# Two-layer transformer forward pass with gated linear and differential attention

A Trainium2 kernel in Tile, and a series of changes to it. Each change is traced through the code, then its result is given.

Most matrix products split each float32 operand into a high and a low float32r part, and `mm3` adds three matmuls per product in PSUM. The differential attention in `diff` is a software pipeline over 64 pairs of head and row tile: `step(i)` scores tile i, transposes and splits tile i - 1, multiplies finished pairs by the values, and prepares the projections of tiles i + 8 to i + 10. There the four compute engines run in the order in which the code issues their work, and semaphores placed from the recorded tile accesses order the engines against each other. The scores and the projections in `values` rotate through two "A" slots of PSUM, the other PSUM tiles of `diff` through four "B" slots, and many SBUF tiles through the tags "h", "w" and "raw". Values and attention results pass through the DRAM tiles `v_dram` and `o_dram`.

## The inputs

The reference program's inputs, by name, type and shape:

~~~text
x: float32 [1, 1024, 1024]
p: float32 [2, 1, 1024, 256]
norm_mix: float32 [2, 1024]
norm_ffn: float32 [2, 1024]
ffn_w_in: float32 [2, 1024, 5632]
ffn_w_out: float32 [2, 2816, 1024]
ple_norm: float32 [2, 1024]
ple_w_gate: float32 [2, 1024, 1024]
ple_w_proj: float32 [2, 256, 1024]
gla_w_in: float32 [1, 1024, 3104]
gla_w_gate_f: float32 [1, 16, 512]
gla_b_gate_f: float32 [1, 512]
gla_w_gate_b: float32 [1, 16, 512]
gla_b_gate_b: float32 [1, 512]
gla_g_out: float32 [1, 256]
gla_w_out: float32 [1, 1024, 1024]
diff_w_in: float32 [1, 1024, 3072]
diff_g_q: float32 [1, 2, 64]
diff_g_k: float32 [1, 2, 64]
diff_lam_q1: float32 [1, 64]
diff_lam_k1: float32 [1, 64]
diff_lam_q2: float32 [1, 64]
diff_lam_k2: float32 [1, 64]
diff_g_sub: float32 [1, 128]
diff_w_out: float32 [1, 1024, 1024]
ssd_w_in: float32 [0, 1024, 6208]
ssd_conv_w: float32 [0, 5, 4096]
ssd_conv_b: float32 [0, 4096]
ssd_dt_bias_f: float32 [0, 32]
ssd_a_log_f: float32 [0, 32]
ssd_dt_bias_b: float32 [0, 32]
ssd_a_log_b: float32 [0, 32]
ssd_d: float32 [0, 32]
ssd_g_norm: float32 [0, 2048]
ssd_w_out: float32 [0, 2048, 1024]
dil_w_in: float32 [0, 1024, 9216]
dil_g_q: float32 [0, 3, 64]
dil_g_k: float32 [0, 3, 64]
dil_w_out: float32 [0, 1024, 1024]
~~~

## The kernel

This version passes the check below. Parts that the changes do not touch are left out, as marked.

~~~python
import itertools
import math
from contextlib import ExitStack
import concourse.bass as bass
import concourse.tile as tile
from concourse import mybir
from concourse._compat import with_exitstack
F32 = mybir.dt.float32
F32R = mybir.dt.float32r
U32 = mybir.dt.uint32
AF = mybir.ActivationFunctionType
ALU = mybir.AluOpType
AX = mybir.AxisListType
PSUM = bass.MemoryType.PSUM
DRAM = bass.MemoryType.DRAM
P = 128
S = 1024
D = 1024
KT = D // P
NT = S // P
DFF = 2816
NJ = DFF // P
NG = NJ // 2
EPS = 1e-6
GH = 4
GDV = 256
CH = 64
NC = S // CH
TAU = 16.0
Q_SCALE = 128 ** -0.5
PACE = 3.1
DH = 8
LAMBDA_INIT = 0.8 - 0.6 * math.exp(-0.3)
ATT_SCALE = 64 ** -0.5
ALL = slice(None)
def f32(ap):
    return ap.bitcast(F32)
def sl(i, n=P):
    return slice(i * n, (i + 1) * n)
def both(pair, *idx):
    return pair[0][idx], pair[1][idx]
# ... lines 42 to 52 left out
):
# ... lines 54 to 56 left out
    const = ctx.enter_context(tc.tile_pool(name="const", bufs=1))
    praw = ctx.enter_context(tc.tile_pool(name="praw", bufs=4))
    pw = ctx.enter_context(tc.tile_pool(name="pw", bufs=6))
    ph = ctx.enter_context(tc.tile_pool(name="ph", bufs=8))
    tiny = ctx.enter_context(tc.tile_pool(name="tiny", bufs=4))
    psA = ctx.enter_context(tc.tile_pool(name="psA", bufs=2, space=PSUM))
    psB = ctx.enter_context(tc.tile_pool(name="psB", bufs=4, space=PSUM))
    dram = ctx.enter_context(tc.tile_pool(name="dram", bufs=1, space=DRAM))
    ident = const.tile([P, P], F32, name="ident")
    nc.sync.dma_start(ident, c_ident)
    identr = const.tile([P, P], F32R, name="identr")
    nc.vector.tensor_copy(identr, ident)
    mhalf = const.tile([P, 8], F32, name="mhalf")
    nc.vector.memset(mhalf, -0.5)
    def ptA(name):
        return psA.tile([P, 2, 512], F32, tag="A", name=name)
    def ptB(name):
        return psB.tile([P, 512], F32, tag="B", name=name)
    def ht(name, shape=None):
        return ph.tile([P] + (shape or [D]), F32, tag="h", name=name)
    def rawt(name, shape=None):
        return praw.tile([P] + (shape or [D]), F32, tag="raw", name=name)
    def open_pool(name, side="left"):
        return tc.alloc_tile_pool(name=name, bufs=1, side=side, reuse_waits="tile")
    def hi_lo(src, hi, lo, lo_eng=None):
        nc.scalar.copy(hi, src)
        (lo_eng or nc.vector).tensor_tensor(lo, src, f32(hi), ALU.subtract)
    def load_w(fill, shape, name, pool=None, tag="w", bufs=6, lo_eng=None):
        raw = rawt(name + "_raw", shape)
        for dst, src in fill(raw):
            nc.sync.dma_start(dst, src)
        hi = (pool or pw).tile([P] + shape, F32R, tag=tag, name=name + "_hi", bufs=bufs)
        lo = (pool or pw).tile([P] + shape, F32R, tag=tag, name=name + "_lo", bufs=bufs)
        hi_lo(raw, hi, lo, lo_eng or nc.gpsimd)
        return hi, lo
    def w_cols(w, k0, nk, c0, ncol):
        return w[k0 * P:(k0 + nk) * P, c0:c0 + ncol].rearrange("(k p) f -> p k f", p=P)
    def load_cols(w, k0, nk, c0, ncol, name):
        return load_w(lambda r: [(r, w_cols(w, k0, nk, c0, ncol))], [nk, ncol], name)
    def mm3(ps, lhs, rhs, start, stop):
        (lh, ll), (rh, rl) = lhs, rhs
        nc.tensor.matmul(ps, lh, rl, start=start, stop=False)
        nc.tensor.matmul(ps, ll, rh, start=False, stop=False)
        nc.tensor.matmul(ps, lh, rh, start=False, stop=stop)
    def rstd_of(ss, n, scale, name):
        r = tiny.tile([P, n], F32, tag=f"rstd{n}", name=name)
        nc.gpsimd.tensor_scalar(r, ss, scale, EPS, ALU.mult, ALU.add)
        nc.gpsimd.tensor_tensor(r, r, mhalf[:, :n], op=ALU.pow)
        return r
    def load_g(row, name):
        g = const.tile([P, D], F32, tag="grow", name=name)
        nc.sync.dma_start(g, row.partition_broadcast(P))
        return g
    def transpose_t(xn, hi, lo, name):
        for j in range(2):
            ps = ptB(f"{name}_tp{j}").rearrange("p (k t) -> p k t", t=P)
            for i in range(4):
                nc.tensor.transpose(ps[:, i, :], xn[:, sl(j * 4 + i)], ident)
            hi_lo(ps, hi[:, sl(j, 4), :], lo[:, sl(j, 4), :])
    def norm_t(h, g, hilo, name):
        xn = rawt(name + "_xn")
        ss = tiny.tile([P, 1], F32, tag="ss", name=name + "_ss")
        nc.scalar.activation(xn, h, AF.Square, accum_out=ss)
        r = rstd_of(ss, 1, 1.0 / D, name + "_r")
        nc.vector.scalar_tensor_tensor(xn, h, r, g, ALU.mult, ALU.mult)
        transpose_t(xn, hilo[0], hilo[1], name)
    def half_tiles(pool, half, name):
        return tuple(pool.tile([P, KT, 512], F32R, tag=f"x{half}{i}", name=f"{name}{half}{i}") for i in range(2))
    def hx_t(hx, t):
        return both(hx[t // 4], ALL, ALL, sl(t % 4))
    def hx_kt(hx, k, t):
        return both(hx[t // 4], ALL, k, sl(t % 4))
    def hx_k(hx, k, half):
        return both(hx[half], ALL, k)
    def dump(i, h):
        if dbg is not None:
            for t in range(NT):
                nc.sync.dma_start(dbg[i, sl(t), :], h[t])
    def gla(hx, hx_pool, norm_half):
        w_in, w_out = gla_w_in[0], gla_w_out[0]
        pool = open_pool("gla")
        mf = pool.tile([P, P], F32, name="mf")
        nc.sync.dma_start(mf, c_mask)
        reset = pool.tile([P, 512], F32, name="reset")
        nc.vector.memset(reset, 1.0)
        nc.vector.memset(reset.rearrange("p (c i) -> p c i", i=P)[:, :, 0:1], 0.0)
        scores = pool.tile([P, NT, P], F32, name="scores")
        ob = pool.tile([P, NT, GDV], F32, name="ob")
        wg = pool.tile([64, 512], F32, name="wg")
# ... lines 146 to 148 left out
        bg = const.tile([P, 2, GH], F32, name="bg")
        nc.sync.dma_start(bg[:, 0, :], gla_b_gate_f[0].rearrange("(h p) -> p h", p=P))
        nc.sync.dma_start(bg[:, 1, :], gla_b_gate_b[0].rearrange("(h p) -> p h", p=P))
        gout = pool.tile([P, GDV], F32, name="gout")
        nc.sync.dma_start(gout, gla_g_out[0].partition_broadcast(P))
        rs = const.tile([P, GH, NT], F32, name="rs")
        o_dram = dram.tile([S, D], F32, name="o_dram")
        r_dram = dram.tile([S, D], F32, name="r_dram")
        zT = pool.tile([64, S], F32, name="zT")
# ... lines 158 to 161 left out
        wz = tuple(pw.tile([P, KT, 64], F32R, tag="w", name=f"wz{i}") for i in range(2))
# ... lines 163 to 170 left out
        class W:
            def __init__(self, c0, ncol, name):
                self.c0, self.ncol, self.name = c0, ncol, name
                self.nk = 1024 // ncol
                self.raw, self.pair = {}, {}
            def load(self):
                for i in range(KT // self.nk):
                    self.raw[i] = rawt(f"{self.name}_raw{i}", [self.nk, self.ncol])
                    nc.sync.dma_start(self.raw[i], w_cols(w_in, i * self.nk, self.nk, self.c0, self.ncol))
            def split(self, i):
                pair = tuple(pw.tile([P, self.nk, self.ncol], F32R, tag="w", name=f"{self.name}_{i}{j}") for j in range(2))
                raw = self.raw.pop(i)
                nc.scalar.copy(pair[0], raw)
                for c in (sl(0, self.nk // 2), sl(1, self.nk // 2)):
                    nc.gpsimd.tensor_tensor(pair[1][:, c], raw[:, c], f32(pair[0][:, c]), ALU.subtract)
                self.pair[i] = pair
            def parts(self):
                return range(KT // self.nk)
            def at(self, k):
                return both(self.pair[k // self.nk], ALL, k % self.nk)
        def trans_proj(w, dst, key, nm):
            t = ht(nm + "T", [2, 512])
            dst[key] = t.rearrange("p a b -> p (a b)")
            ps = ptA(nm + "ps")
            for half in range(2):
                for k in range(KT):
                    mm3(ps[:, half, :], w.at(k), hx_k(hx, k, half), k == 0, k == KT - 1)
                    yield 0.65
            nc.scalar.copy(t, ps)
        def tok_proj(w, emit, nm):
            for g in range(NT - 2, -1, -2):
                ps = ptA(nm + f"ps{g}").rearrange("p a (b f) -> p (a b) f", f=GDV)
                for i in (1, 0):
                    for k in range(KT):
                        mm3(ps[:, i, :], hx_kt(hx, k, g + i), w.at(k), k == 0, k == KT - 1)
                        if k % 2:
                            yield 0.65
                emit(g, ps[:, 0:2, :])
        def v_out(h):
            def emit(t, ps):
                v = pool.tile([P, 2, GDV], F32, tag="v", name=f"v{h}_{t}", bufs=7)
                nc.scalar.copy(v, ps)
                vt[h, t], vt[h, t + 1] = v[:, 0, :], v[:, 1, :]
            return emit
        def r_out(h):
            def emit(t, ps):
                r = pool.tile([P, 2, GDV], F32, tag="r", name=f"r{h}_{t}", bufs=2)
                nc.scalar.copy(r, ps)
                nc.sync.dma_start(r_dram[t * P:(t + 2) * P, sl(h, GDV)].rearrange("(b p) f -> p b f", p=P), r)
            return emit
# ... lines 221 to 248 left out
        def gates(h, d):
            B = ht(f"B{h}_{d}")
# ... lines 251 to 279 left out
            m = pool.tile([P, 3, NT], F32, tag="mid", name=f"mid{h}_{d}", bufs=4)
# ... lines 281 to 290 left out
        def prep(h, d, t):
# ... lines 292 to 294 left out
            ex = pool.tile([P, 2, P], F32, tag="ex", name="ex" + nm, bufs=2)
# ... lines 296 to 299 left out
            qk = tuple(pool.tile([P, 2, P], F32R, tag=f"qk{i}", name=f"qk{i}{nm}", bufs=3) for i in range(2))
            hi_lo(ex, qk[0], qk[1])
            vv = tuple(pool.tile([P, GDV], F32R, tag=f"vv{i}", name=f"vv{i}{nm}", bufs=2) for i in range(2))
            st["x", h, d, t] = (ex, qk, vv)
        def score(h, d, t):
# ... lines 305 to 308 left out
            ku = tuple(pool.tile([P, P], F32R, tag=f"ku{i}", name=f"ku{i}{nm}", bufs=2) for i in range(2))
# ... lines 310 to 316 left out
            else:
                nc.vector.copy_predicated(scores[:, t, :], mf.bitcast(U32), sp[:, :P])
                pT = tuple(pool.tile([P, P], F32R, tag=f"p{i}", name=f"p{i}{nm}", bufs=2) for i in range(2))
                hi_lo(scores[:, t, :], pT[0], pT[1])
                st["p", h, d, t] = pT
        def update(h, d, t, last):
# ... lines 323 to 331 left out
            w = pool.tile([P, GDV], F32, tag="wst", name="wst" + nm, bufs=2)
# ... lines 333 to 337 left out
            s2 = tuple(pool.tile([P, GDV], F32R, tag=f"s{i}", name=f"s{i}{nm}", bufs=2) for i in range(2))
# ... lines 339 to 341 left out
        def output(h, d, t):
# ... lines 343 to 355 left out
            o = pool.tile([P, GDV], F32, tag="o", name="o" + nm, bufs=2)
# ... lines 357 to 363 left out
        def run(gen):
            for _ in gen:
                pass
# ... lines 367 to 369 left out
        steps = [(h, d, t) for h in range(GH) for d in (1, 0)
                 for t in (range(NT) if d == 0 else range(NT - 1, -1, -1))]
        filler = jobs([("q", 1), ("k", 1), ("v", 1), ("r", 0), ("q", 2), ("k", 2), ("v", 2),
                       ("q", 3), ("k", 3), ("v", 3), ("r", 1), ("r", 2)])
        due = 0.0
        def pump(amount):
            nonlocal due
            due += amount
            while due > 0:
                c = next(filler, None)
                if c is None:
                    return
                due -= c
        E = mybir.EngineType
        with tc.manual_schedule(engines={E.PE, E.DVE, E.Activation, E.Pool}):
            prep(*steps[0])
            gg = None
            for i in range(len(steps) + 1):
                now = steps[i] if i < len(steps) else None
                was = steps[i - 1] if i else None
                if i + 1 < len(steps):
                    prep(*steps[i + 1])
                if now:
                    if i % 16 == 1 and now[0] + 1 < GH:
                        gg = itertools.chain(gates(now[0] + 1, 1), gates(now[0] + 1, 0))
                    score(*now)
                pump(PACE * 0.4)
                if was:
                    update(*was, last=(i - 1) % 16 in (7, 15))
                if gg is not None and i % 16 >= 1:
                    next(gg, None)
                    if i % 16 == 14:
                        run(gg)
                pump(PACE * 0.3)
                if was:
                    h = was[0]
                    output(*was)
                    if i % 16 == 0:
                        nc.gpsimd.tensor_scalar(rs[:, h, :], rs[:, h, :], 1.0 / GDV, EPS, ALU.mult, ALU.add)
                        nc.gpsimd.tensor_tensor(rs[:, h, :], rs[:, h, :], mhalf, op=ALU.pow)
                pump(PACE * 0.3)
# ... lines 411 to 415 left out
        wo = [load_w(lambda r, k=k: [(r, w_out[sl(k), :])], [D], f"gwo{k}", pool, f"wo{k}", 2,
                     nc.vector if k % 2 else nc.gpsimd) for k in range(KT)]
        hs, gated = [], {}
        for t in range(NT):
            h = ht(f"h{t}")
            nc.sync.dma_start(h, x[sl(t), :])
            hs.append(h)
        def gate_t(t):
            o, r = rawt(f"go{t}o", [GH, GDV]), rawt(f"go{t}r", [GH, GDV])
            nc.sync.dma_start(o.rearrange("p a b -> p (a b)"), o_dram[sl(t), :])
            nc.sync.dma_start(r.rearrange("p a b -> p (a b)"), r_dram[sl(t), :])
            nc.scalar.activation(r, r, AF.Silu)
            for h in range(GH):
                nc.vector.scalar_tensor_tensor(o[:, h, :], o[:, h, :], rs[:, h, t:t + 1], r[:, h, :], ALU.mult, ALU.mult)
            return o.rearrange("p a b -> p (a b)")
        return hs, out_tiles(hs, wo, gate_t, "go"), pool
    def out_tiles(hs, wo, source, nm):
        src, pair = {}, {}
        for i in range(NT + 2):
            if i < NT:
                src[i] = source(i)
            if 1 <= i <= NT:
                pair[i - 1] = tuple(pw.tile([P, KT, P], F32R, tag="w", name=f"{nm}t{i}{j}") for j in range(2))
                transpose_t(src.pop(i - 1), pair[i - 1][0], pair[i - 1][1], f"{nm}t{i - 1}")
            if i >= 2:
                t = i - 2
# ... lines 442 to 445 left out
                h2 = hs[t].rearrange("p (a b) -> p a b", b=512)
                nc.vector.tensor_tensor(h2, h2, ps, ALU.add)
                yield t
    def ffn(layer, hs, hx, hx_pool):
# ... lines 450 to 452 left out
        def in_proj(j):
            nm = f"f{layer}_{j}"
            ws = [load_cols(w_in, 0, KT, c + j * P, P, f"{nm}w{i}") for i, c in enumerate((0, DFF))]
            pair = tuple(left.tile([P, S], F32R, tag="act", name=f"{nm}a{i}", bufs=6) for i in range(2))
            wos[j] = load_w(lambda r: [(r, w_out[sl(j), :])], [D], nm + "o", left, "wo", 4)
            sil = left.tile([P, 2, 512], F32, tag="sil", name=nm + "sil", bufs=2)
# ... lines 459 to 465 left out
            for half in range(2):
                nc.scalar.activation(sil[:, half, :], pss[0][:, half, :], AF.Silu)
                nc.vector.tensor_tensor(sil[:, half, :], sil[:, half, :], pss[1][:, half, :], ALU.mult)
                hi_lo(sil[:, half, :], pair[0][:, sl(half, 512)], pair[1][:, sl(half, 512)])
            acts[j] = pair
        def out_tile(g, t):
            for n in range(2):
                ps = ptB(f"f{layer}o{g}_{t}_{n}")
                cs = sl(n, 512)
                for i, j in enumerate((2 * g, 2 * g + 1)):
                    mm3(ps, both(acts[j], ALL, sl(t)), both(wos[j], ALL, cs), i == 0, i == 1)
                nc.vector.tensor_tensor(hs[t][:, cs], hs[t][:, cs], ps, ALU.add)
        for j in range(NJ):
            in_proj(j)
            if j >= 2 and j % 2 == 0:
                for t in range(NT):
                    out_tile(j // 2 - 1, t)
        hx_pool.release()
        def tiles():
            for t in range(NT):
                out_tile(NG - 1, t)
                yield t
        return tiles(), left
    def ple_weights(layer):
        right = open_pool(f"plew{layer}", "right")
        wgt = [load_w(lambda r, k=k: [(r, ple_w_gate[layer][sl(k), :])], [D], f"pg{layer}{k}", right, f"pg{k}", 2)
               for k in range(KT)]
        wpr = [load_w(lambda r, k=k: [(r, ple_w_proj[layer][sl(k), :])], [D], f"pp{layer}{k}") for k in range(2)]
        return right, wgt, wpr
    def ple_norm_t(layer, h, g, t, scr):
        nm = f"pn{layer}{t}"
        pair = tuple(scr.tile([P, KT, P], F32R, tag=f"pn{i}", name=f"{nm}{i}", bufs=2) for i in range(2))
        norm_t(h, g, pair, nm)
        pt = scr.tile([P, 256], F32, tag="pt", name=nm + "pt", bufs=2)
        nc.sync.dma_start(pt, p[layer, 0][sl(t), :])
        ps = ptB(nm + "pps")
        for i in range(2):
            nc.tensor.transpose(ps[:, sl(i)], pt[:, sl(i)], ident)
        pp = tuple(scr.tile([P, 256], F32R, tag=f"pp{i}", name=f"{nm}pp{i}", bufs=2) for i in range(2))
        hi_lo(ps[:, 0:256], pp[0], pp[1])
        return pair, pp
    def ple_t(layer, h, t, normed, wgt, wpr, scr):
        nm = f"pl{layer}{t}"
        pair, pp = normed
        sig = scr.tile([P, 2, 512], F32, tag="sig", name=nm + "sig")
# ... lines 511 to 515 left out
        for n in range(2):
            pps = ptB(f"{nm}p{n}")
            for k in range(2):
                mm3(pps, both(pp, ALL, sl(k)), both(wpr[k], ALL, sl(n, 512)), k == 0, k == 1)
            nc.vector.tensor_tensor(sig[:, n, :], sig[:, n, :], pps, ALU.mult)
            nc.vector.tensor_tensor(h[:, sl(n, 512)], h[:, sl(n, 512)], sig[:, n, :], ALU.add)
    def diff(hx, close_hx, h_dram):
        w_in, w_out = diff_w_in[0], diff_w_out[0]
        pool = open_pool("diff")
        o_dram = dram.tile([S, D], F32, name="od_dram")
        gd = const.tile([P, D], F32, tag="grow", name="gd")
        gqk, gsub = gd[:, 0:256], gd[:, 256:384]
        nc.sync.dma_start(gqk[:, 0:128], diff_g_q[0].rearrange("a b -> (a b)").partition_broadcast(P))
        nc.sync.dma_start(gqk[:, 128:256], diff_g_k[0].rearrange("a b -> (a b)").partition_broadcast(P))
        nc.vector.tensor_scalar(gqk[:, 0:128], gqk[:, 0:128], ATT_SCALE, None, ALU.mult)
        nc.sync.dma_start(gsub, diff_g_sub[0].partition_broadcast(P))
        nc.vector.tensor_scalar(gsub, gsub, 1.0 - LAMBDA_INIT, None, ALU.mult)
        lam = rawt("lam", [6, 64])
        for i, a in enumerate((diff_lam_q1, diff_lam_q2, diff_lam_k1, diff_lam_k2)):
            nc.sync.dma_start(lam[:, i, :], a[0].partition_broadcast(P))
        nc.vector.tensor_tensor(lam[:, 4:6, :], lam[:, 0:2, :], lam[:, 2:4, :], ALU.mult)
        ls = const.tile([P, 2], F32, name="ls")
        nc.vector.tensor_reduce(ls, lam[:, 4:6, :], AX.X, ALU.add)
        nc.scalar.activation(ls, ls, AF.Exp)
        neglam = const.tile([P, 1], F32, name="neglam")
        nc.vector.tensor_tensor(neglam, ls[:, 1:2], ls[:, 0:1], ALU.subtract)
        nc.vector.tensor_scalar(neglam, neglam, -LAMBDA_INIT, None, ALU.add)
        N = DH * NT
        wq, wv, kst, qs, vs, st = {}, {}, {}, {}, {}, {}
        raws = {}
        v_dram = dram.tile([S, D], F32, name="v_dram")
        g4 = lambda z: z.rearrange("p (g d) -> p g d", d=64)
        sw = lambda z: z.rearrange("p (g s d) -> p g s d", s=2, d=32)
        def v_load(b, i):
            if b < 4:
                raws["v", b, i] = r = rawt(f"dwv{b}{i}_raw", [4, 256])
                nc.sync.dma_start(r, w_cols(w_in, 4 * i, 4, 2 * D + b * 256, 256))
        def v_split(b, i):
            if b >= 4:
                return
            raw = raws.pop(("v", b, i))
            wv[b, i] = tuple(ht(f"dwv{b}{i}{j}", [4, 256]) for j in range(2))
            hi, lo = (w.bitcast(F32R) for w in wv[b, i])
            nc.scalar.copy(hi, raw)
            nc.gpsimd.tensor_tensor(lo, raw, f32(hi), ALU.subtract)
        def values():
            for b in range(4):
                for half in range(2):
                    ps = ptA(f"dv{b}{half}").rearrange("p a (b f) -> p (a b) f", f=256)
                    for i in range(4):
                        for k in range(KT):
                            w = tuple(w.bitcast(F32R)[:, k % 4] for w in wv[b, k // 4])
                            mm3(ps[:, i, :], hx_kt(hx, k, 4 * half + i), w, k == 0, k == KT - 1)
                        if half == 0 and i == 0:
                            v_load(b + 1, 0)
                        if i == 2:
# ... lines 572 to 576 left out
                    v = pw.tile([P, 4, 256], F32, tag="w", name=f"dvo{b}{half}")
                    nc.scalar.copy(v, ps)
                    nc.sync.dma_start(v_dram[half * 512:(half + 1) * 512, sl(b, 256)]
                                      .rearrange("(k p) f -> p k f", p=P), v)
                    yield
        def load_v(h):
            if h < DH:
                raws["h", h] = r = rawt(f"dv{h}_raw", [NT, P])
                nc.sync.dma_start(r, v_dram[:, sl(h)].rearrange("(k p) f -> p k f", p=P))
        def split_v(h):
            if h < DH:
                raw = raws.pop(("h", h))
                vs[h] = tuple(pw.tile([P, NT, P], F32R, tag="w", name=f"dv{h}{j}") for j in range(2))
                hi_lo(raw, vs[h][0], vs[h][1], nc.gpsimd)
        def load_raw(hh, i):
            if hh < DH:
                raws[hh, i] = r = rawt(f"dqk{hh}{i}_raw", [4, 256])
                nc.sync.dma_start(r[:, :, 0:P], w_cols(w_in, 4 * i, 4, hh * P, P))
                nc.sync.dma_start(r[:, :, P:256], w_cols(w_in, 4 * i, 4, D + hh * P, P))
        def split_hi(hh, i):
            if hh < DH:
                src, tag = (ph, "h") if hh % 2 else (pw, "w")
                pair = tuple(src.tile([P, 4, 256], F32R, tag=tag, name=f"dw{hh}{i}{j}") for j in range(2))
                wq[hh, i] = pair
                nc.scalar.copy(pair[0], raws[hh, i])
        def split_lo(hh, i, eng, part=None):
            if hh < DH:
                pair, raw = wq[hh, i], raws[hh, i]
                c = ALL if part is None else sl(part, 2)
                eng.tensor_tensor(pair[1][:, c], raw[:, c], f32(pair[0][:, c]), ALU.subtract)
        def att_s(i):
            h, t = divmod(i, NT)
            pss = []
            for c in range(2):
                ps = ptA(f"da{h}_{t}s{c}")
                for n in range(2):
                    for s in range(2):
                        nc.tensor.matmul(ps[:, n, :], qs[i][:, c, :], kst[h][:, 2 * c + s, sl(n, 512)],
                                         start=s == 0, stop=s == 1)
                pss.append(ps)
            mx = tiny.tile([P, 2], F32, tag="mx", name=f"da{i}mx")
            l = tiny.tile([P, 2], F32, tag="l", name=f"da{i}l")
            st["s", i] = (pss, mx, l, [])
        def att_max(i, c):
            pss, mx, l, es = st["s", i]
            nc.vector.tensor_reduce(mx[:, c:c + 1], pss[c], AX.XY, ALU.max, negate=True)
        def att_exp(i, c):
            pss, mx, l, es = st["s", i]
            e = ph.tile([P, 2, 512], F32, tag="h", name=f"da{i}e{c}")
            nc.scalar.activation(e, pss[c], AF.Exp, bias=mx[:, c:c + 1], accum_out=l[:, c:c + 1])
            es.append(e)
        def att_coef(i):
            pss, mx, l, es = st["s", i]
            r = tiny.tile([P, 2], F32, tag="rl", name=f"da{i}r", bufs=8)
            nc.vector.reciprocal(r, l)
            cf = tiny.tile([P, 1], F32, tag="cf", name=f"da{i}cf")
            nc.vector.scalar_tensor_tensor(cf, l[:, 0:1], neglam, r[:, 1:2], ALU.mult, ALU.mult)
            st["c", i] = (r, cf)
        def att_d(i):
            es = st.pop(("s", i))[3]
            r, cf = st.pop(("c", i))
            nc.vector.scalar_tensor_tensor(es[0], es[1], cf, es[0], ALU.mult, ALU.add)
            st["d", i] = es[0].rearrange("p a b -> p (a b)")
            st["l", i] = r
        def att_t(i):
            e = st.pop(("d", i))
            pss = []
            for j in range(2):
                ps = ptB(f"da{i // NT}_{i % NT}_tp{j}").rearrange("p (k t) -> p k t", t=P)
                for k in range(4):
                    nc.tensor.transpose(ps[:, k, :], e[:, sl(j * 4 + k)], ident)
                pss.append(ps)
            if i % 2 == 0:
                st["dt"] = tuple(pool.tile([P, KT, 2, P], F32R, tag=f"dt{j}", name=f"da{i}dt{j}") for j in range(2))
            st["t", i] = (pss, st["dt"])
        def att_hi(i, j):
            pss, dt = st["t", i]
            nc.scalar.copy(dt[0][:, sl(j, 4), i % 2, :], pss[j])
        def att_lo(i, j):
            pss, dt = st["t", i]
            nc.vector.tensor_tensor(dt[1][:, sl(j, 4), i % 2, :], pss[j], f32(dt[0][:, sl(j, 4), i % 2, :]), ALU.subtract)
        def att_v(i):
            h = i // NT
            st.pop(("t", i - 1))
            dt = st.pop(("t", i))[1]
            av = ptB(f"da{h}_{i % NT}av")
            for k in range(KT):
                mm3(av[:, 0:256], both(vs[h], ALL, k), tuple(z[:, k].rearrange("p a t -> p (a t)") for z in dt),
                    k == 0, k == KT - 1)
            st["v", i] = av
        def att_oc(i):
            oT = pool.tile([P, 256], F32, tag="oT", name=f"da{i}oT")
            nc.scalar.copy(oT, st.pop(("v", i))[:, 0:256])
            st["oT", i] = oT
        def att_ot(i):
            oT = st.pop(("oT", i))
            ps = ptB(f"da{i // NT}_{i % NT}_ob").rearrange("p (a t) -> p a t", t=P)
            for j in range(2):
                nc.tensor.transpose(ps[:, j, :], oT[:, sl(j)], ident)
            ss = tiny.tile([P, 2], F32, tag="ss2", name=f"da{i}ss")
            oT = oT.rearrange("p (a t) -> p a t", t=P)
            nc.scalar.copy(oT, ps[:, 0:2, :])
            o = pool.tile([P, 2, P], F32, tag="o", name=f"da{i}o", bufs=1)
            for j in range(2):
                nc.scalar.activation(o[:, j, :], oT[:, j, :], AF.Square, scale=st["l", i - 1 + j][:, 0:1],
                                     accum_out=ss[:, j:j + 1])
            rr = rstd_of(ss, 2, 1.0 / P, f"da{i}rr")
            for j in range(2):
                nc.gpsimd.tensor_tensor(rr[:, j:j + 1], rr[:, j:j + 1], st.pop(("l", i - 1 + j))[:, 0:1], ALU.mult)
            st["o", i] = (oT, o, rr)
        def att_out(i):
            h, t = divmod(i, NT)
            oT, o, rr = st.pop(("o", i))
            for j in range(2):
                nc.vector.scalar_tensor_tensor(o[:, j, :], oT[:, j, :], rr[:, j:j + 1], gsub, ALU.mult, ALU.mult)
            nc.sync.dma_start(o_dram[(t - 1) * P:(t + 1) * P, sl(h)].rearrange("(j p) f -> p j f", p=P), o)
        def pr_mm(u):
            h, t = divmod(u, NT)
            ps = ptB(f"dp{h}_{t}")
            for k in range(KT):
                mm3(ps[:, 0:256], hx_kt(hx, k, t), both(wq[h, k // 4], ALL, k % 4), k == 0, k == KT - 1)
            rope = pool.tile([P, 2, 64], F32, tag="rope", name=f"rope{u}", bufs=2)
            nc.sync.dma_start(rope, c_rope[t])
            st["ps", u] = (ps, rope)
        def pr_sq(u):
            ps, rope = st.pop(("ps", u))
            if u % 2 == 0:
                tmp = rawt(f"dp{u}tmp", [4, 256])
            elif u < NT:
                tmp = pw.tile([P, 4, 256], F32, tag="w", name=f"dp{u}tmp")
            else:
                tmp = ht(f"dp{u}tmp", [4, 256])
            nc.scalar.copy(tmp[:, 1, :], ps[:, 0:256])
            nc.scalar.activation(tmp[:, 0, :], ps[:, 0:256], AF.Square)
            st["p", u] = (tmp, rope)
        def pr_r(u):
            ss = tiny.tile([P, 4], F32, tag="ss4", name=f"dp{u}ss")
            nc.vector.tensor_reduce(ss, g4(st["p", u][0][:, 0, :]), AX.X, ALU.add)
            st["r", u] = rstd_of(ss, 4, 1.0 / 64, f"dp{u}r")
        def pr_n(u):
            tmp = st["p", u][0]
            r = st.pop(("r", u))
            nc.vector.tensor_tensor(g4(tmp[:, 1, :]), g4(tmp[:, 1, :]), r.unsqueeze(2).broadcast_to([P, 4, 64]), ALU.mult)
        def pr_rope(u):
            tmp, rope = st["p", u]
            qk, a, b = tmp[:, 1, :], tmp[:, 2, :], tmp[:, 3, :]
            nc.gpsimd.tensor_tensor(qk, qk, gqk, ALU.mult)
            nc.gpsimd.tensor_tensor(g4(a), g4(qk), rope[:, 0:1, :].broadcast_to([P, 4, 64]), ALU.mult)
            for s in range(2):
                nc.gpsimd.tensor_tensor(sw(b)[:, :, s, :], sw(qk)[:, :, 1 - s, :],
                                        rope[:, 1:2, sl(s, 32)].broadcast_to([P, 4, 32]), ALU.mult)
            nc.gpsimd.tensor_tensor(a, a, b, ALU.add)
        def pr_hl(u):
            a = st.pop(("p", u))[0][:, 2, :]
            hl = pool.tile([P, 640], F32R, tag="hl", name=f"hl{u}", bufs=2)
            qq = hl[:, 0:256].rearrange("p (c d) -> p c d", d=128)
            kk = hl[:, 256:640].rearrange("p (c d) -> p c d", d=192)
            nc.scalar.copy(qq[:, :, 0:64], g4(a)[:, 0:2, :])
            nc.scalar.copy(kk[:, :, 0:64], g4(a)[:, 2:4, :])
            nc.gpsimd.tensor_tensor(qq[:, :, 64:128], g4(a)[:, 0:2, :], f32(qq[:, :, 0:64]), ALU.subtract)
            nc.gpsimd.tensor_tensor(kk[:, :, 64:128], g4(a)[:, 2:4, :], f32(kk[:, :, 0:64]), ALU.subtract)
            nc.scalar.copy(kk[:, :, 128:192], g4(a)[:, 2:4, :])
            st["hl", u] = (qq, kk)
        def pr_t_mm(u):
            qq, kk = st.pop(("hl", u))
            tk, tq = (ptB(f"dp{u}{z}").bitcast(F32R).rearrange("p (c t) -> p c t", t=P) for z in ("tk", "tq"))
            for c in range(2):
                for s in range(2):
                    nc.tensor.transpose(tk[:, 2 * c + s, :], kk[:, c, s * 64:s * 64 + P], identr)
            for c in range(2):
                nc.tensor.transpose(tq[:, c, :], qq[:, c, :], identr)
            st["tp", u] = (tk, tq)
        def pr_t_copy(u):
            h, t = divmod(u, NT)
            tk, tq = st.pop(("tp", u))
            if t == 0:
                kst[h] = pool.tile([P, 4, S], F32R, tag="kst", name=f"kst{h}", bufs=2)
            nc.scalar.copy(kst[h][:, :, sl(t)], f32(tk))
            qs[u] = pool.tile([P, 2, P], F32R, tag="q", name=f"dq{u}", bufs=9)
            nc.scalar.copy(qs[u], f32(tq[:, 0:2, :]))
        def step(i):
            odd = i % 2 == 1
            cur, pa, av, ot, ou = (0 <= j < N for j in (i, i - 1, i - 2, i - 3, i - 4))
            av, ot, ou = av and odd, ot and not odd, ou and odd
            u, pu, pt = i + 10, i + 9, i + 8
            has_u, has_pu, has_pt = (0 <= j < N for j in (u, pu, pt))
            hh, ut = divmod(u, NT)
            if has_u and ut == 2:
                load_raw(hh + 1, 0)
            if has_u and ut == 4:
                load_raw(hh + 1, 1)
            if i >= 0 and i % NT == 0:
                load_v(i // NT)
            if cur:
                att_s(i)
            if has_pt and odd:
                pr_t_mm(pt)
            if av:
                att_v(i - 2)
            if pa:
                att_t(i - 1)
            if cur:
                att_max(i, 0)
                att_max(i, 1)
            if has_pu:
                pr_n(pu)
                pr_rope(pu)
            if ou:
                att_out(i - 4)
            if pa and not odd:
                att_hi(i - 1, 0)
            if has_pt and odd and False:
                pr_t_copy(pt)
            if cur:
                att_exp(i, 0)
            if has_pt and odd and not False:
                pr_t_copy(pt)
            if pa and not odd:
                att_hi(i - 1, 1)
            if cur:
                att_exp(i, 1)
            if av:
                att_oc(i - 2)
            if pa and odd:
                att_hi(i - 1, 0)
                att_hi(i - 1, 1)
            if cur and odd:
                att_coef(i)
                att_d(i)
            if pa:
                att_lo(i - 1, 0)
                att_lo(i - 1, 1)
            if has_u:
                pr_mm(u)
            if cur and not odd:
                att_coef(i)
                att_d(i)
            if has_u:
                pr_sq(u)
                pr_r(u)
            if has_pu:
                pr_hl(pu)
            if ot:
                att_ot(i - 3)
            if has_pt and not odd:
                pr_t_mm(pt)
                pr_t_copy(pt)
            if i >= 0 and i % NT == 1:
                split_v(i // NT)
            if has_u and ut == (5 if hh else 7):
                split_hi(hh + 1, 0)
                split_lo(hh + 1, 0, nc.gpsimd, 0)
            if has_u and ut == (6 if hh else 7):
                split_lo(hh + 1, 0, nc.gpsimd, 1)
                split_hi(hh + 1, 1)
                split_lo(hh + 1, 1, nc.vector, 0)
            if has_u and ut == 7:
                split_lo(hh + 1, 1, nc.vector, 1)
        for j in range(2):
            v_load(0, j)
# ... lines 837 to 839 left out
        E = mybir.EngineType
        with tc.manual_schedule(engines={E.PE, E.DVE, E.Activation, E.Pool}):
# ... lines 842 to 845 left out
                split_lo(0, j, nc.vector)
            for i in range(-10, 0):
                step(i)
                for j in range(4 if i < -6 else 3):
                    next(gen, None)
            for _ in gen:
                pass
            for i in range(0, N + 4):
                step(i)
        close_hx[1]()
        pool.release()
        close_hx[0]()
        pool = open_pool("diffo")
        wo = [load_w(lambda r, k=k: [(r, w_out[sl(k), :])], [D], f"dwo{k}", pool, f"wo{k}", 2,
                     nc.vector if k % 2 else nc.gpsimd) for k in range(KT)]
        hs = []
        for t in range(NT):
            h = ht(f"h2_{t}")
            nc.sync.dma_start(h, h_dram[sl(t), :])
            hs.append(h)
        def load_o(t):
            o = rawt(f"do{t}")
            nc.sync.dma_start(o, o_dram[sl(t), :])
            return o
# ... lines 870 to 874 left out
    for t in range(NT):
        xt = ht(f"x{t}")
        nc.sync.dma_start(xt, x[sl(t), :])
        xs.append(xt)
    def norm_half(half):
        for t in range(4 * half, 4 * half + 4):
            norm_t(xs[t], g, hx_t(hx, t), f"nx{t}")
    hs, tiles, left = gla(hx, hx_pool, norm_half)
    h_dram = dram.tile([S, D], F32, name="h_dram")
    for layer in range(2):
# ... lines 885 to 902 left out
        if layer == 0:
            g2 = scr.tile([P, D], F32, name="g2")
            nc.sync.dma_start(g2, norm_mix[1].partition_broadcast(P))
        normed = {}
        for t in range(NT + 1):
            if t < NT:
                normed[t] = ple_norm_t(layer, hs[t], g, t, scr)
            if t >= 1:
                u = t - 1
                ple_t(layer, hs[u], u, normed[u], wgt, wpr, scr)
                dst = h_dram if layer == 0 else out
                nc.sync.dma_start(dst[sl(u), :], hs[u])
                if layer == 0 and u < 4:
                    norm_t(hs[u], g2, both(hx0, ALL, ALL, sl(u)), f"nd{u}")
        dump(3 * layer + 2, hs)
        wright.release()
        if layer == 1:
            scr.release()
        else:
            hx1_pool = open_pool("hxd1", "right")
            hx1 = half_tiles(hx1_pool, 1, "hxd")
# ... lines 924 to 927 left out
_INS = ['x', 'p', 'norm_mix', 'norm_ffn', 'ffn_w_in', 'ffn_w_out', 'ple_norm', 'ple_w_gate', 'ple_w_proj',
# ... lines 929 to 931 left out
_OUTS = [((1, 1024, 1024), 'float32')]
def _constants():
# ... lines 934 to 938 left out
    cos, sin = np.cos(ang), np.sin(ang)
    rope = np.stack([np.concatenate([cos, cos], 1), np.concatenate([-sin, sin], 1)], 1)
    rope = rope.reshape(NT, P, 2, 64)
    return {
        'c_ident': np.eye(P, dtype=np.float32),
        'c_mask': fwd.astype(np.float32),
        'c_rope': np.ascontiguousarray(rope, dtype=np.float32),
    }
def kernel(**inputs):
# ... lines 948 to 951 left out
    from concourse.bass_utils import run_bass_kernel_spmd as _run
    nc = _bacc.Bacc("TRN2", target_bir_lowering=False, num_devices=1)
    arrays, args = {}, []
    given = {name: _np.ascontiguousarray(inputs[name]) for name in _INS}
    given.update(_constants())
    for name, a in given.items():
        arrays[f"in_{name}_dram"] = a
        args.append(nc.dram_tensor(f"in_{name}_dram", a.shape, _mybir.dt.from_np(a.dtype), kind="ExternalInput").ap())
    for i, (shape, dtype) in enumerate(_OUTS):
        dt = _mybir.dt.from_np(_np.dtype(dtype))
        args.append(nc.dram_tensor(f"out_{i}_dram", shape, dt, kind="ExternalOutput").ap())
# ... lines 963 to 967 left out
~~~

## The check

Each version is built for the chip and then run in the instruction-level simulator with its race detector on. The run must end, and the outputs must be finite and agree with the reference within bounds. A version can fail by a data race (a PSUM bank conflict among them), a semaphore race, a deadlock, NaN or inf, wrong values, a read of memory that it has not written, or a refusal by the build. The simulator fills memory that was never written with NaN and refuses most reads of bytes that still belong to an earlier tile. Tile gives a tile its slot at its first write; tiles of one tag take their slots in the order in which the code first writes them, while other ready work may be reordered; a deadlock over slots is found when the kernel is built.

## Change 1, to the kernel above

~~~diff
--- before.py
+++ after.py
@@ -769,10 +769,10 @@
                 load_v(i // NT)
             if cur:
                 att_s(i)
+            if av:
+                att_v(i - 2)
             if has_pt and odd:
                 pr_t_mm(pt)
-            if av:
-                att_v(i - 2)
             if pa:
                 att_t(i - 1)
             if cur:
@@ -785,18 +785,16 @@
                 att_out(i - 4)
             if pa and not odd:
                 att_hi(i - 1, 0)
-            if has_pt and odd and False:
-                pr_t_copy(pt)
             if cur:
                 att_exp(i, 0)
-            if has_pt and odd and not False:
-                pr_t_copy(pt)
             if pa and not odd:
                 att_hi(i - 1, 1)
             if cur:
                 att_exp(i, 1)
             if av:
                 att_oc(i - 2)
+            if has_pt and odd:
+                pr_t_copy(pt)
             if pa and odd:
                 att_hi(i - 1, 0)
                 att_hi(i - 1, 1)
~~~

The change issues att_v ahead of pr_t_mm in odd steps and moves the odd-step pr_t_copy behind att_oc. Two things are to be checked: whether the "B" slots that att_t needs are freed by att_oc and pr_t_copy without either waiting on att_t, and whether kst and qs are still filled before the att_s that reads them.

In an odd step the Tensor engine first writes "B" tiles in the order av, tk, tq, the two of `att_t(i - 1)`, then the ps of `pr_mm`: six tiles over `bufs=4`. Every older "B" tile had its readers issued in the step before, so the first four find slots. The second `att_t` tile needs av's slot back. Its reader `att_oc(i - 2)` stands, within that step's Activation work, behind only the two `att_exp` calls and ahead of both `att_hi`; its single oT slot is freed by `att_out(i - 4)`, issued on the Vector engine before `att_lo`. Those exps need `att_s`, `att_max` and two "h" slots; "h" then holds at most four wq tiles, `es[0]` of i - 1 and the two new ones, seven of eight, because the tmp still live has even u and lies in "raw". `pr_t_copy` follows, waits for transposes ahead of `att_t`, and frees tk and tq.

`pt` is i + 8. Head h's last slice, u = 8h + 7, is copied in step 8h - 1, and `att_s(8h)` reads `kst[h]` in step 8h. At the copy `qs[i]` to `qs[i + 8]` make nine tiles, which is `bufs=9`.

Verdict: it passes the check.

Result: the version passed the check.

## Change 2, to the kernel above

~~~diff
--- before.py
+++ after.py
@@ -785,11 +785,11 @@
                 att_out(i - 4)
             if pa and not odd:
                 att_hi(i - 1, 0)
-            if has_pt and odd and False:
+            if has_pt and odd and True:
                 pr_t_copy(pt)
             if cur:
                 att_exp(i, 0)
-            if has_pt and odd and not False:
+            if has_pt and odd and not True:
                 pr_t_copy(pt)
             if pa and not odd:
                 att_hi(i - 1, 1)
~~~

The change flips two constant guards so that the odd-step pr_t_copy is issued before att_exp(i, 0) instead of after it. Two things are to be checked: whether the transposes into tk and tq can finish without any Activation instruction issued after pr_t_copy, and whether exactly one of the two guarded calls pops st["tp", u] in each odd step.

In an odd step the Tensor engine issues `att_s(i)`, then the six transposes of `pr_t_mm(pt)`. `att_s(i)` needs the two "A" slots, whose last readers are `att_max` and `att_exp` of step i - 1. The last four "B" tiles of that even step are the ps of `pr_mm`, the ps of `att_ot`, and that step's tk and tq. Their readers are Activation instructions of `pr_sq`, `att_ot` and `pr_t_copy`, all issued in step i - 1. The operands qq and kk come from `pr_hl`, which ran for this tile in step i - 1, since pu is i + 9. The target `qs[pt]` is the ninth tile beside `qs[i]` to `qs[i + 7]`, over `bufs=9`. So `pr_t_copy` waits for earlier work alone, and nothing it needs stands behind the exps.

The guard `has_pt and odd and True` runs in every odd step with a valid pt, and `has_pt and odd and not True` never does. `pr_t_mm(pt)` stores `st["tp", u]` once, and one call pops it. Even steps keep their own adjacent pair of calls.

Verdict: it passes the check.

Result: the version passed the check.

## Change 3, on top of change 1

~~~diff
--- before.py
+++ after.py
@@ -844,11 +844,11 @@
                 split_lo(0, j, nc.vector)
             for i in range(-10, 0):
                 step(i)
-                for j in range(4 if i < -6 else 3):
+                for j in range(3):
                     next(gen, None)
             for _ in gen:
                 pass
-            for i in range(0, N + 4):
+            for i in range(0, N + 2):
                 step(i)
         close_hx[1]()
         pool.release()
~~~

The change draws three items from gen after every warm-up step and ends the main loop at N + 2 instead of N + 4. Two things are to be checked: whether the work left in gen is completed before load_v(0) reads v_dram, and whether every pair of tiles, the last included, passes through att_ot and att_out so that o_dram is fully written.

The loop `for _ in gen:` stands between the warm-up and the main loop and runs gen to its end, whatever the draws have left; ten steps now call `next` 30 times in place of 34. `load_v(i // NT)` is guarded by `i >= 0`, so `load_v(0)` is issued in step 0, behind every store that gen issues. This order holds.

N is `DH * NT` = 64, and `range(0, N + 2)` ends with i = 65. The last pair, tiles 62 and 63, reaches `att_v(i - 2)` and `att_oc(i - 2)` in step 65. Its `att_ot(i - 3)` belongs to step 66 and its `att_out(i - 4)` to step 67; the `att_out` of step 65 serves tile 61. Tile 63 is h = 7, t = 7, so its `att_out` alone would store rows 768 to 1023 of columns 896 to 1023. That block of `o_dram` is never written. `load_o(6)` and `load_o(7)` read whole rows of 1024 columns, 128 of them the simulator's NaN fill. A chip would lack the same block of the attention result.

Verdict: it produces NaN or inf.

Result: the version produced NaN or inf.

~~~text
NonfiniteError: od_dram_11663 has 16384 nan elements, 12.5%
~~~

## Change 4, on top of change 1

~~~diff
--- before.py
+++ after.py
@@ -737,23 +737,21 @@
             nc.gpsimd.tensor_tensor(kk[:, :, 64:128], g4(a)[:, 2:4, :], f32(kk[:, :, 0:64]), ALU.subtract)
             nc.scalar.copy(kk[:, :, 128:192], g4(a)[:, 2:4, :])
             st["hl", u] = (qq, kk)
-        def pr_t_mm(u):
+        def pr_t(u):
+            h, t = divmod(u, NT)
             qq, kk = st.pop(("hl", u))
-            tk, tq = (ptB(f"dp{u}{z}").bitcast(F32R).rearrange("p (c t) -> p c t", t=P) for z in ("tk", "tq"))
+            if t == 0:
+                kst[h] = pool.tile([P, 4, S], F32R, tag="kst", name=f"kst{h}", bufs=2)
+            tp = ptB(f"dp{h}_{t}tk").bitcast(F32R).rearrange("p (c t) -> p c t", t=P)
             for c in range(2):
                 for s in range(2):
-                    nc.tensor.transpose(tk[:, 2 * c + s, :], kk[:, c, s * 64:s * 64 + P], identr)
+                    nc.tensor.transpose(tp[:, 2 * c + s, :], kk[:, c, s * 64:s * 64 + P], identr)
+            nc.scalar.copy(kst[h][:, :, sl(t)], f32(tp))
+            tp = ptB(f"dp{h}_{t}tq").bitcast(F32R).rearrange("p (c t) -> p c t", t=P)
             for c in range(2):
-                nc.tensor.transpose(tq[:, c, :], qq[:, c, :], identr)
-            st["tp", u] = (tk, tq)
-        def pr_t_copy(u):
-            h, t = divmod(u, NT)
-            tk, tq = st.pop(("tp", u))
-            if t == 0:
-                kst[h] = pool.tile([P, 4, S], F32R, tag="kst", name=f"kst{h}", bufs=2)
-            nc.scalar.copy(kst[h][:, :, sl(t)], f32(tk))
+                nc.tensor.transpose(tp[:, c, :], qq[:, c, :], identr)
             qs[u] = pool.tile([P, 2, P], F32R, tag="q", name=f"dq{u}", bufs=9)
-            nc.scalar.copy(qs[u], f32(tq[:, 0:2, :]))
+            nc.scalar.copy(qs[u], f32(tp[:, 0:2, :]))
         def step(i):
             odd = i % 2 == 1
             cur, pa, av, ot, ou = (0 <= j < N for j in (i, i - 1, i - 2, i - 3, i - 4))
@@ -771,8 +769,6 @@
                 att_s(i)
             if av:
                 att_v(i - 2)
-            if has_pt and odd:
-                pr_t_mm(pt)
             if pa:
                 att_t(i - 1)
             if cur:
@@ -793,8 +789,6 @@
                 att_exp(i, 1)
             if av:
                 att_oc(i - 2)
-            if has_pt and odd:
-                pr_t_copy(pt)
             if pa and odd:
                 att_hi(i - 1, 0)
                 att_hi(i - 1, 1)
@@ -816,9 +810,8 @@
                 pr_hl(pu)
             if ot:
                 att_ot(i - 3)
-            if has_pt and not odd:
-                pr_t_mm(pt)
-                pr_t_copy(pt)
+            if has_pt:
+                pr_t(pt)
             if i >= 0 and i % NT == 1:
                 split_v(i // NT)
             if has_u and ut == (5 if hh else 7):
~~~

The change merges pr_t_mm and pr_t_copy into pr_t, which copies tk out before tq is transposed and runs late in every step. Two things are to be checked: whether the two "hl" slots hold pr_hl's new tile while pr_t still reads the older one, and whether the "B" slots for both tp tiles are freed by instructions that do not wait on pr_t.

`pr_hl(pu)` with pu = i + 9 is issued before `pr_t(pt)` with pt = i + 8. The two "hl" slots then hold tile i + 8, made in step i - 1, and the new tile i + 9. The latter takes the slot of tile i + 7, whose last readers are the transposes of `pr_t` in step i - 1. That call's two copies wait for these transposes and precede `pr_hl` on the Activation queue, which the Trainium skill's page "PSUM — Partial Sum Buffer" calls a strict FIFO. The slot is free when `pr_hl` starts.

An even step writes six "B" tiles: two of `att_t`, one each of `pr_mm` and `att_ot`, tk and tq. With four slots, tk and tq need those of `att_t`, read by `att_hi` and `att_lo`. An odd step writes av, two of `att_t`, ps, tk and tq; av is read by `att_oc`. All these readers are issued ahead of `pr_t` and need nothing from it. Head h's last slice is still copied in step 8h - 1, and `att_s(8h)` reads it one step later.

Verdict: it passes the check.

Result: the version passed the check.
